# A change to a kernel

A Trainium2 kernel in Tile. Each change is traced through the code before it is run; then its result is given, and at the end why.

## The inputs

From the reference program:

~~~python
D_MODEL = 1024
BATCH = 1
SEQ = 256
DEPTH = 2
GRID_W = 64
CTX_LEN = 256
CONV_DIM = 256
CONV_GROUPS = 4
CONV_K = 3
POOL_DIM = 256
POOL_WINDOWS = (2, 4, 8, 16)
N_POOL = 4
POOL_GROUP_DIM = POOL_DIM // N_POOL
HEAD_DIM = 64
GQA_HEADS = 4
GQA_KV_HEADS = 2
GQA_DIM = GQA_HEADS * HEAD_DIM
GQA_SCALE = HEAD_DIM ** -0.5
MLA_HEADS = 4
MLA_NOPE_DIM = 64
MLA_ROPE_DIM = 32
MLA_QK_DIM = MLA_NOPE_DIM + MLA_ROPE_DIM
MLA_V_DIM = 64
MLA_Q_RANK = 256
MLA_KV_RANK = 128
MLA_DIM = MLA_HEADS * MLA_V_DIM
MLA_SCALE = MLA_QK_DIM ** -0.5
IN_LAYOUT = (("conv", 3 * CONV_DIM), ("pool", POOL_DIM), ("gqa_q", GQA_HEADS * HEAD_DIM),
             ("gqa_kv", 2 * GQA_KV_HEADS * HEAD_DIM), ("mla_q", MLA_Q_RANK), ("mla_kv", MLA_KV_RANK),
             ("mla_kr", MLA_ROPE_DIM))
D_IN = 3 * CONV_DIM + POOL_DIM + GQA_HEADS * HEAD_DIM + 2 * GQA_KV_HEADS * HEAD_DIM + MLA_Q_RANK + MLA_KV_RANK + MLA_ROPE_DIM
D_MIX = CONV_DIM + POOL_DIM + GQA_DIM + MLA_DIM
TOP_K = 2
~~~

The reference program's inputs, by name, type and shape:

~~~text
x: float32 [1, 256, 1024]
c: float32 [1, 1024]
ctx: float32 [1, 256, 1024]
c_ctx: float32 [1024]
w_mod: float32 [2, 1024, 6144]
b_mod: float32 [2, 6144]
norm1: float32 [2, 1024]
norm2: float32 [2, 1024]
w_in: float32 [2, 1024, 1952]
conv_w: float32 [2, 3, 256]
w_pool: float32 [2, 4, 64, 64]
pool_scale: float32 [2, 256]
gqa_q_norm: float32 [2, 64]
gqa_k_norm: float32 [2, 64]
mla_q_norm: float32 [2, 256]
mla_kv_norm: float32 [2, 128]
mla_w_uq: float32 [2, 256, 384]
mla_w_uk: float32 [2, 128, 256]
mla_w_uv: float32 [2, 128, 256]
mla_qk_q_norm: float32 [2, 96]
mla_qk_k_norm: float32 [2, 96]
w_out: float32 [2, 1024, 1024]
w_router: float32 [1024, 16]
b_router: float32 [16]
w_gate: float32 [2, 16, 1024, 1024]
w_up: float32 [2, 16, 1024, 1024]
w_down: float32 [2, 16, 1024, 1024]
~~~

## The kernel

This version passes the check below. Parts that the changes do not touch are left out, as marked.

~~~python
from contextlib import ExitStack
import numpy as np
import concourse.bass as bass
import concourse.tile as tile
from concourse import mybir
from concourse.bass import ds
from concourse._compat import with_exitstack
F32 = mybir.dt.float32
I32 = mybir.dt.int32
FR = mybir.dt.float32r
BF = mybir.dt.bfloat16
AF = mybir.ActivationFunctionType
ALU = mybir.AluOpType
AX = mybir.AxisListType
PSUM = bass.MemoryType.PSUM
ET = mybir.EngineType
D = 1024
EPS = 1e-6
GRID_W = 64
NE = 16
UNIT = 4096
NU = 11
BIG = 1e30
MAGIC = float(0x5F3759DF - 2 ** 31)
C_ID = 0
C_TRI = 128
C_IT = 256
C_GC, C_GS, C_MC, C_MS = 384, 448, 512, 544
C_RC = 576
C_E16 = 1088
C_E4 = 1104
C_II = 1108
C_AV = 1124
C_SW = 1132
C_PG = 1140
C_DT = 1144
C_W = 1400
def const_table():
    return np.stack([const_layer(0), const_layer(1)])
def const_layer(layer):
    c = np.zeros((128, C_W), np.float32)
    p = np.arange(128)
    c[:, C_ID:C_ID + 128] = np.eye(128, dtype=np.float32)
    c[:, C_TRI:C_TRI + 128] = (p[:, None] < p[None, :])
    c[:, C_IT:C_IT + 128] = -(p % (64 if layer else 32))[None, :]
    tok = np.arange(256)
    row = (tok // GRID_W).astype(np.float32)
    col = (tok % GRID_W).astype(np.float32)
    for rot, oc, os_ in ((64, C_GC, C_GS), (32, C_MC, C_MS)):
        n = rot // 4
        inv = np.power(np.float32(10000.0), -np.arange(n, dtype=np.float32) / np.float32(n)).astype(np.float32)
        ang = np.concatenate([row[:, None] * inv, col[:, None] * inv], axis=-1).astype(np.float32)
        for o, f in ((oc, np.cos), (os_, np.sin)):
            t = f(ang).astype(np.float32).reshape(2, 128, rot // 2)
            c[:, o:o + rot] = t.transpose(1, 0, 2).reshape(128, rot)
    t = np.arange(256)
    for ch in range(2):
        for half in range(2):
            w = (2, 4, 8, 16)[2 * ch + half]
            cnt = np.clip(t + w // 2, 0, 256) - np.clip(t - w // 2, 0, 256)
            c[64 * half:64 * half + 64, C_RC + 256 * ch:C_RC + 256 * ch + 256] = (1.0 / cnt)[None, :]
    c[:, C_E16:C_E16 + 16] = (16 - np.arange(16))[None, :]
    c[:, C_E4:C_E4 + 4] = (4 - np.arange(4))[None, :]
    c[:, C_II:C_II + 16] = (64 if layer else 32) * np.arange(16)[None, :]
    for i in range(4):
        for k in range(2):
            c[:, C_AV + 2 * i + k] = 128 * i + p + 1 if layer else 2 * (128 * i + p) + k + 1
    c[:, C_SW:C_SW + 6] = 1.0 / 64
    c[:, C_SW + 6] = 1.0 / 256
    c[:, C_SW + 7] = 1.0 / 128
    c[:, C_PG] = p // 32
    c[:, C_PG + 1] = p // 32 - 4
    if layer:
        c[:, C_DT:C_DT + 256] = 1 + np.arange(256)[None, :]
    else:
        c[:, C_DT:C_DT + 256] = 4096 + 128 * np.arange(256)[None, :] + (p - p // 32 + 4)[:, None]
    return c
ROLES = [
# ... lines 79 to 83 left out
DEPTH = 4
@with_exitstack
def dit_moe_kernel(ctx: ExitStack, tc, x, c, cctx_tok, c_ctx, w_mod, b_mod, norm1, norm2, w_in, conv_w, w_pool,
# ... lines 87 to 89 left out
    V, S, PE, G, SP = nc.vector, nc.scalar, nc.tensor, nc.gpsimd, nc.sync
    pool = ctx.enter_context(tc.tile_pool(name="main", bufs=1))
    dram = ctx.enter_context(tc.tile_pool(name="dram", bufs=1, space=bass.MemoryType.DRAM))
    psum = ctx.enter_context(tc.tile_pool(name="psum", bufs=1, space=PSUM))
    units = [pool.tile([128, UNIT], F32, name=f"u{i}", tag=f"u{i}") for i in range(NU)]
    x0 = pool.tile([128, 2, D], F32, name="x0")
    x1 = [pool.tile([128, D], F32, name=f"x{k + 2}", tag=f"x{k + 2}") for k in range(2)]
    gen = [0]
    def fresh(u, dt):
        gen[0] += 1
        units[u] = pool.tile([128, UNIT], dt, name=f"u{u}_{gen[0]}", tag=f"u{u}")
        return units[u]
    def fresh_x(k, dt):
        gen[0] += 1
        x1[k] = pool.tile([128, D], dt, name=f"x{k + 2}_{gen[0]}", tag=f"x{k + 2}")
        return x1[k]
    def X(i):
        return x0[:, i] if i < 2 else x1[i - 2]
    ident = pool.tile([128, 128], F32, name="ident")
    st = pool.tile([128, 64], F32, name="st")
    ab = pool.tile([128, 2, 2, 8], F32, name="ab")
    W = pool.tile([128, 3712], F32, name="W")
    wuq = W[:, 2688:3456].rearrange("p (k n) -> p k n", k=2)
    m_dram = dram.tile([2, 2, 6 * D], F32, name="m_dram")
    h2d = dram.tile([512 * 4, 256], F32, name="h2d")
    yd = dram.tile([4096 + 256 * 128, 256], F32, name="yd")
    hd = dram.tile([16 * 128, 256], F32, name="hd")
    def bank(tag="b", name="ps"):
        return psum.tile([128, 512], F32, name=name, tag=tag, bufs={"b": 2, "c": 2, "t": 2, "o": 1, "mod": 1}[tag])
    turn = [0]
    def bank2(name="ps"):
        turn[0] += 1
        return bank("bc"[turn[0] % 2], name=name)
    def bcast_row(src, n):
        return bass.AP(tensor=src.tensor, offset=src.offset, ap=[[0, 128], [1, n]])
    def rsqrt(y, v, hv, t):
        V.tensor_scalar(t.bitcast(I32), v.bitcast(I32), 1, None, op0=ALU.logical_shift_right)
        V.tensor_scalar(y.bitcast(I32), t.bitcast(I32), -1.0, MAGIC, op0=ALU.mult, op1=ALU.add)
        V.tensor_scalar(hv, v, 0.5, None, op0=ALU.mult)
        for _ in range(3):
            V.tensor_tensor(t, y, y, op=ALU.mult)
            V.tensor_tensor(t, t, hv, op=ALU.mult)
            V.scalar_tensor_tensor(y, t, 1.5, y, op0=ALU.subtract, op1=ALU.mult)
    def rsqrt1(y, v, hv, t):
        V.tensor_scalar(t.bitcast(I32), v.bitcast(I32), 1, None, op0=ALU.logical_shift_right)
        V.tensor_scalar(y.bitcast(I32), t.bitcast(I32), -1.0, MAGIC, op0=ALU.mult, op1=ALU.add)
        V.tensor_scalar(hv, v, 0.5, None, op0=ALU.mult)
        for _ in range(3):
            V.scalar_tensor_tensor(t, y, hv, y, op0=ALU.mult, op1=ALU.mult)
            V.scalar_tensor_tensor(y, t, 1.5, y, op0=ALU.subtract, op1=ALU.mult)
    def stats(i, n=1):
        return st[:, i:i + n]
    ctx.enter_context(tc.manual_schedule(engines={ET.SP}))
    big = []
    def big_load(dst, src):
        i = SP.dma_start(dst, src)
        if len(big) >= DEPTH:
            tc.add_manual_dep(i.ins, big[-DEPTH].ins.name,
                              mybir.DependencyInfo(mybir.DependencyClass.Sync, mybir.DependencyReason.DATA),
                              reason="bounded number of loads in flight")
        big.append(i)
    def cond(craw, sc):
        SP.dma_start(craw[:, 0], c.rearrange("o (p j) -> p (o j)", j=8))
        SP.dma_start(craw[:, 1], c_ctx.rearrange("(p j) -> p j", j=8))
        V.memset(sc, 0.0)
        for v in range(2):
            S.activation(sc[:, :, v], craw[:, v], AF.Silu)
        return sc
    def cond_at(a, b):
        return cond(W[:, a:a + 16].rearrange("p (v j) -> p v j", v=2), W[:, b:b + 256].rearrange("p (j m) -> p j m", j=8))
    sc0 = cond_at(3328, 3456)
    S.dma_start(ident, cst[0, :, C_ID:C_ID + 128])
    def mod_range(L, cc, stage, ureg, sc, after=None):
        m = ureg[:, 0:512]
        nm = None if cc == 1 else ureg[:, 512:1024]
        for v in range(2):
            S.dma_start(m[v::32, :], b_mod[L, 2048 * cc:2048 * cc + 2048].rearrange("(g n) -> g n", g=4))
            if cc == 0:
                S.dma_start(nm[64 + v::32, :], norm1[L].rearrange("(h n) -> h n", h=2))
            elif cc == 2:
                S.dma_start(nm[v:64:32, :], norm2[L].rearrange("(h n) -> h n", h=2))
        ps = bank("mod", name="psm")
        for j in range(8):
            t = stage[j % len(stage)]
            big_load(t, w_mod[L, :, 2048 * cc:2048 * cc + 2048].rearrange("(p j) n -> p j n", j=8)[:, j])
            for g in range(4):
                PE.matmul(ps[32 * g:32 * g + 32, :], sc[:, j, :], t[:, 512 * g:512 * g + 512],
                          start=(j == 0), stop=(j == 7), tile_position=(0, 32 * g))
            if after is not None:
                after(j)
        V.tensor_tensor(m, ps, m, op=ALU.add)
        if cc == 0:
            V.scalar_tensor_tensor(m[64:128], m[64:128], 1.0, nm[64:128], op0=ALU.add, op1=ALU.mult)
            pc = bank("mod", name="pc")
            pick = ident.rearrange("p (q h n) -> p h q n", q=2, h=2)[:, :, :, 0:2]
            for j in range(4):
                PE.matmul(pc[:, 8 * j:8 * j + 8], m[:, 128 * j:128 * j + 128], pick, start=True, stop=True)
            V.tensor_copy(ab.rearrange("p q v (h j) -> p (q v) h j", h=2), pc[:, 0:32].rearrange("p (j h w) -> p w h j", h=2, w=4))
        else:
            if cc == 2:
                V.scalar_tensor_tensor(m[0:64], m[0:64], 1.0, nm[0:64], op0=ALU.add, op1=ALU.mult)
            for v in range(2):
                G.dma_start(m_dram[L, v, 2048 * cc:2048 * cc + 2048].rearrange("(g n) -> g n", g=4), m[v::32, :])
    def mod_bc(dst, L, v, q):
        G.dma_start(dst, bcast_row(m_dram[L, v, 1024 * q:1024 * q + 1024], 1024))
    def layer_consts(L):
        R = ROLES[L]
        SM = units[R["SM"]]
        o = [C_W]
        def sm(n):
            a = SM[:, o[0]:o[0] + n]
            o[0] += n
            assert o[0] <= UNIT
            return a
        k = {}
        CS = k["CS"] = SM[:, 0:C_W]
# ... lines 206 to 240 left out
        CS, gg, gm, Cg, Sg, Cm, Sm = (K[n] for n in ("CS", "gg", "gm", "Cg", "Sg", "Cm", "Sm"))
# ... lines 242 to 257 left out
    def load_win(L, which, h):
        R = ROLES[L]
        wv = w_in[L].rearrange("(j p) n -> p j n", p=128)
        lo = (1024 if which == "A" else 0) + 512 * h
        n = min(512, 1952 - lo)
        t = units[R[which][h]][:, 0:8 * n].rearrange("p (j n) -> p j n", j=8)
        for q in range(2):
            big_load(t[:, 4 * q:4 * q + 4], wv[:, 4 * q:4 * q + 4, lo:lo + n])
        return t
    def attn_layer(L, K, win_a, mid, prefetch, combine):
        last = L == 1
        R = ROLES[L]
        strm = [0, 0, 1, 1]
        CS = K["CS"]
        nlat = 1 if last else 2
        NQ = 256 * nlat
# ... lines 274 to 277 left out
        XH = [W[:, 0:1024], W[:, 1024:2048]]
        order = [0, 1] if last else [1, 0]
        def split(h, l, src, eng):
            i = S.copy(h, src)
            eng.tensor_tensor(l, src, h.bitcast(F32), op=ALU.subtract)
            return i
        wring, slot = [], [0]
        def set_ring(ts):
            wring[:] = [t.rearrange("p (q n) -> p q n", q=2) for t in ts]
        if last:
            t = fresh(R["B"][0], FR)
            set_ring([t[:, 1024 * k:1024 * k + 1024] for k in range(4)])
        def follow(i, before):
            if before is not None:
                tc.add_manual_dep(i.ins, before.ins.name,
                                  mybir.DependencyInfo(mybir.DependencyClass.NoSync, mybir.DependencyReason.SCHED_ONLY),
                                  reason="the first stream goes ahead")
        def wslot(src):
            k = slot[0] % len(wring)
            slot[0] += 1
            n = int(np.prod(src.shape[1:]))
            h, l = (wring[k][:, q, 0:n] for q in range(2))
            if len(src.shape) == 3:
                h, l = (a_.rearrange("p (j n) -> p j n", j=src.shape[1]) for a_ in (h, l))
            i = split(h, l, src, V)
            if last and slot[0] <= 4:
                follow(i, combine.after)
            return h, l
        early = []
        if last:
            early = [wslot(win_a[0][:, j, 0:512]) for j in range(3)]
        scaled = None
        for s in order:
            for i in (2 * s, 2 * s + 1):
                scr = combine(i)
                follow(S.activation(scr, X(i), AF.Square, accum_out=stats(i)), scaled)
                V.tensor_scalar(stats(4 + i), stats(i), 1.0 / D, EPS, op0=ALU.mult, op1=ALU.add)
            k = 2 * s
            rsqrt(stats(8 + k, 2), stats(4 + k, 2), stats(12 + k, 2), stats(16 + k, 2))
            for i in (2 * s, 2 * s + 1):
                S.activation(XH[i % 2], X(i), AF.Copy, scale=stats(8 + i))
            ts = slice(256 * s, 256 * s + 256)
            for jh in range(4):
                pt = bank("t", name="pt")
                for jj in range(2):
                    for i in range(2):
                        PE.transpose(pt[:, 256 * jj + 128 * i:256 * jj + 128 * i + 128], XH[i][:, 128 * (2 * jh + jj):128 * (2 * jh + jj) + 128], ident)
                for jj in range(2):
                    j = 2 * jh + jj
                    o_ = units[R["CT"]][:, 256 * j:256 * j + 256] if last else raw[:, j, ts]
                    src = pt[:, 256 * jj:256 * jj + 256]
                    if not last:
                        (S.copy if jj else V.tensor_copy)(o_, src)
                    else:
                        V.tensor_scalar(o_, src, ab[:, 1, s, j:j + 1], ab[:, 0, s, j:j + 1], op0=ALU.mult, op1=ALU.add)
                        scaled = split(HTh[:, j, ts], HTl[:, j, ts], o_, G)
        if not last:
            set_ring([fresh_x(k, FR) for k in range(2)])
            early = [wslot(win_a[0][:, j, 0:512]) for j in range(2)]
            for j in range(8):
                for s in order:
                    o_ = raw[:, j, 256 * s:256 * s + 256]
                    A, B = ab[:, 1, s, j:j + 1], ab[:, 0, s, j:j + 1]
# ... lines 341 to 344 left out
                split(HTh[:, j], HTl[:, j], raw[:, j], G)
        def mm3(ps, xh, xl, yh, yl, first, end):
            PE.matmul(ps, xh, yh, start=first, stop=False)
            PE.matmul(ps, xh, yl, start=False, stop=False)
            PE.matmul(ps, xl, yh, start=False, stop=end)
        if last:
            ZL = units[R["ZA"]][:, 0:2 * 928].rearrange("p (t n) -> p t n", t=2)
            ZC = units[R["ZA"]][:, 1856:1856 + 832].rearrange("p (t n) -> p t n", t=2)
        else:
            ZL = units[R["ZA"]][:, 0:4 * 928].rearrange("p (t n) -> p t n", t=4)
        def zp(s, a, b):
            if last and s == 1:
                lo = a - 256 if a < 512 else a - 512
                return ZC[:, 0:2, lo:lo + b - a]
            return ZL[:, 2 * s:2 * s + 2, a:b]
        def za(i, a, b):
            return zp(i // 2, a, b)[:, i % 2]
        QQ, KK = units[R["QQ"]], units[R["KK"]]
        QG = QQ[:, 0:2 * NQ].rearrange("p (k t) -> p k t", k=2)
        KG = QQ[:, 2 * NQ:2 * NQ + 512]
        QM = QQ[:, 2 * NQ + 512:6 * NQ + 512].rearrange("p (h t) -> p h t", h=4)
        if last:
            KM = QQ[:, 2048:4096].rearrange("p (h t) -> p h t", h=4)
            VM = units[R["ZA"]][:, 2688:3712].rearrange("p (t n) -> p t n", t=4)
        else:
            KM = KK[:, 0:2048].rearrange("p (h t) -> p h t", h=4)
            VM = KK[:, 2048:3072].rearrange("p (t n) -> p t n", t=4)
        PPu = units[R["PP"]]
        QKM = PPu[:, 0:1536].rearrange("p (t h d) -> p t h d", t=2, d=96)
        KM2 = PPu[:, 1536:3072].rearrange("p (t h d) -> p t h d", t=2, d=96)
        QN = PPu[:, 3072:3840].rearrange("p (t h d) -> p t h d", t=2, d=64)
        MT = W[:, 0:768].rearrange("p (k t c) -> p k t c", k=3, t=2)
        SQ = W[:, 768:1536].rearrange("p (t h d) -> p t h d", t=2, d=64)
# ... lines 378 to 380 left out
        def proj(tiles, seg, tags):
            kvonly = last and tiles[0] >= 2
            lo, hi = [(256, 512), (160, 416)][seg] if kvonly else [(0, 512), (0, 416)][seg]
            pss = [bank(t_) for t_ in tags]
            for j in range(8):
                wh, wl = early.pop(0) if early else wslot(win_a[seg][:, j, lo:hi])
                for i, ps in zip(tiles, pss):
                    ti = slice(128 * i, 128 * i + 128)
                    mm3(ps[:, 0:hi - lo], HTh[:, j, ti], HTl[:, j, ti], wh, wl, j == 0, j == 7)
            for i, ps in zip(tiles, pss):
                evac(i, seg, ps[:, 96:256] if kvonly and seg else ps)
# ... lines 392 to 532 left out
        TC = 256 * nlat
        ns = nlat
        CT = units[R["CT"]][:, 0:8 * TC].rearrange("p (k t) -> p k t", k=8)
        o = [8 * TC if last else 0]
        def cv(n):
            a = units[R["CV"]][:, o[0]:o[0] + n]
            o[0] += n
            return a
# ... lines 541 to 544 left out
        def sv(a):
            return a.rearrange("p (s t) -> p s t", s=ns)
# ... lines 547 to 549 left out
        def zt(ch):
            ps = bank("b")
            for jq in range(2):
                wh, wl = wslot(win_b[ch // 4][:, 4 * jq:4 * jq + 4, 128 * (ch % 4):128 * (ch % 4) + 128])
                for jj in range(4):
                    j = 4 * jq + jj
                    mm3(ps[:, 0:TC], wh[:, jj], wl[:, jj], HTh[:, j, 0:TC], HTl[:, j, 0:TC], j == 0, j == 7)
            return ps
        def v2(ps):
            return ps[:, 0:TC].rearrange("p (s t) -> p s t", s=ns)
# ... lines 560 to 595 left out
        for s0, nk in ([(0, 4)] if last else [(2, 2), (0, 4)]):
            NK = 128 * nk
            ksl = slice(128 * s0, 128 * s0 + NK)
            cq, ncq = pst[s0 // 2][:, 8], pst[s0 // 2][:, 9]
            for hp in range(4):
                po = bank("o", name="po")
                PTs = [PTb[(2 * hp + hh) % 4] for hh in range(2)]
                for hh in range(2):
                    h = 2 * hp + hh
                    pos = 2 * (h % 2) + h // 2 if h < 4 else h
                    for qt in range(2):
# ... lines 607 to 618 left out
                        P = Pb[n % 3][:, 0:NK]
# ... lines 620 to 670 left out
        for n, i in enumerate(ts):
# ... lines 672 to 686 left out
            ss, vv, rr = stats(i), stats(4 + i), stats(8 + i)
            S.activation((x1[0][:, 512:1024] if last else W[:, 2048:2560]).bitcast(BF), X(i), AF.Square, accum_out=ss)
            V.tensor_tensor(h2, X(i), A2[v], op=ALU.mult)
            for jh in range(2):
# ... lines 691 to 696 left out
            V.tensor_scalar(vv, ss, 1.0 / D, EPS, op0=ALU.mult, op1=ALU.add)
            rsqrt1(rr, vv, stats(12 + i), stats(16 + i))
            V.scalar_tensor_tensor(lg[:, n], plog[:, 16 * i:16 * i + 16], rr, lb[:, v], op0=ALU.mult, op1=ALU.add)
            def shift(before, i=i, h2=h2, rr=rr, v=v, n=n):
                V.scalar_tensor_tensor(h2, h2, rr, B2[v], op0=ALU.mult, op1=ALU.add)
                if not last:
                    S.dma_start(h2d[512 * i:512 * i + 512].rearrange("(p g) f -> p (g f)", g=4), h2)
            choose(n, lg[:, n], shift)
            if n == 1 and not last:
                prefetch(2)
        prefetch(4)
        r = finish(lambda: prefetch(5))
        hold.__exit__(None, None, None)
        return r
    def read_counts(cnt, most):
        return nc.values_load_multi_w_load_instructions(cnt[0:1, 0:NE + 1], min_val=0, max_val=most)[1]
    def router(L, K, ts, H2):
        NT = len(ts)
        SL = 64 if L else 32
        I = 128 * NT // SL
        I0 = 4
        CS = K["CS"]
        SM = units[ROLES[L]["SM"]]
        o = [2424 if L else C_W]
        def ru(*shape):
            n = int(np.prod(shape))
            a = SM[:, o[0]:o[0] + n]
            o[0] += n
            assert o[0] <= 3843
            if len(shape) == 1:
                return a
            nm = "abcd"[:len(shape)]
            return a.rearrange("p (%s) -> p %s" % (" ".join(nm), " ".join(nm)), **dict(zip(nm, shape)))
# ... lines 730 to 736 left out
        den, ohh = ru(NT), ru(NT, 2, I)
        e4, e16 = CS[:, C_E4:C_E4 + 4], CS[:, C_E16:C_E16 + 16]
        av = CS[:, C_AV:C_AV + 2 * 4].rearrange("p (t k) -> p k t", k=2)
        gwt = st[:, 32:32 + 2 * NT].rearrange("p (k t) -> p k t", k=2)
        if L:
            ohw = ru(2, NT, 16)
            sp = x1[0][:, 0:512].rearrange("p (w k n) -> p w k n", w=2, k=2)
            M1, M2 = ([ru(2, 128), sp[:, w]] for w in range(2))
            OH = W[:, 3584:3616].rearrange("p (t e) -> p t e", e=16)
            pos1 = W[:, 3616:3648].rearrange("p (t e) -> p t e", e=16)
            keep = fresh_x(1, FR)
            iota1 = keep[:, 512:768]
            V.tensor_copy(iota1, CS[:, C_DT:C_DT + 256])
            XT = [W[:, 2048 + 512 * k:2560 + 512 * k].rearrange("p (i j t) -> p i j t", i=2, j=8) for k in range(2)]
            OHG = [keep[:, 768 + 128 * k:896 + 128 * k].rearrange("p (c s) -> p c s", c=2) for k in range(2)]
        else:
# ... lines 753 to 756 left out
            cf, key, cmax = ru(16), ru(16), ru(1)
        def select(e, pair, k):
            for c in range(2):
                V.tensor_scalar(OHG[k][:, c], iota1[:, 64 * pair:64 * pair + 64].bitcast(F32), pos1[:, c, e:e + 1],
                                OH[:, c, e:e + 1], op0=ALU.is_equal, op1=ALU.mult)
        def gather(k):
            pg = bank("mod", name="pg")
            for i in range(2):
                for c_ in range(2):
                    for g in range(4):
                        PE.matmul(pg[32 * g:32 * g + 32, 256 * i:256 * i + 256],
                                  OHG[k][:, c_, 32 * i:32 * i + 32].bitcast(F32), H2[c_][:, 256 * g:256 * g + 256],
                                  start=(c_ == 0), stop=(c_ == 1), tile_position=(0, 32 * g))
            return pg
        def spread(k, pg):
            for i in range(2):
                V.transpose(out=XT[k][:, i], in_=pg[:, 256 * i:256 * i + 256].rearrange("p (q j) -> p j q", j=8))
        MG = 1.5 * 2.0 ** 23 * SL
# ... lines 775 to 778 left out
        cnt_i = st[:, 40:57].bitcast(I32)
        def first_max(src, wts, dst, tmp, n, k, op=ALU.is_equal):
            m, m2 = ms[:, n, 2 * k:2 * k + 1], ms[:, n, 2 * k + 1:2 * k + 2]
            V.tensor_reduce(m, src, axis=AX.X, op=ALU.max)
            V.scalar_tensor_tensor(tmp, src, m, wts, op0=ALU.is_equal, op1=ALU.mult)
            V.tensor_reduce(m2, tmp, axis=AX.X, op=ALU.max)
            V.tensor_scalar(dst, tmp, m2, None, op0=op)
        def choose(n, lg, shift):
# ... lines 787 to 846 left out
            for k in range(2):
                PE.matmul(pb, M1[n][:, k], M2[n][:, k], start=(n == k == 0), stop=(n == NT - 1 and k == 1))
            if not L and n < NT - 1:
                gate_weights(n)
        def gate_weights(n):
            V.tensor_scalar(s[:, n], s[:, n], 0.5, 0.5, op0=ALU.mult, op1=ALU.add)
            V.tensor_tensor(pr2[:, :, n], oh[:, :, n], s[:, None, n].to_broadcast([128, 2, 16]), op=ALU.mult)
            V.tensor_reduce(gwt[:, :, n], pr2[:, :, n], axis=AX.X, op=ALU.add)
            V.tensor_tensor(den[:, n:n + 1], gwt[:, 0, n:n + 1], gwt[:, 1, n:n + 1], op=ALU.add)
            V.reciprocal(den[:, n:n + 1], den[:, n:n + 1])
            V.tensor_scalar(gwt[:, :, n], gwt[:, :, n], den[:, n:n + 1], None, op0=ALU.mult)
        def finish(full):
            if L:
                tvs = W[:, 3328:3456].rearrange("p (w n) -> p w n", w=2)
                V.tensor_copy(tvs, pb.rearrange("p (w n) -> p w n", w=2))
                full()
                return dict(read=lambda: read_counts(cnt_i, 256), tvs=tvs, keep=keep, XT=XT, select=select, gather=lambda k: spread(k, gather(k)))
            ig = W[:, 3328:3392].bitcast(I32)
            isx = W[:, 3392:3648].bitcast(I32)
            ti = tu[:, 2].bitcast(I32)
            def rows_in(dst, src, t):
                V.tensor_scalar(t, src, -1.0, 0.0, op0=ALU.add, op1=ALU.max)
                V.tensor_scalar(t, t, -2, None, op0=ALU.bitwise_and)
                V.tensor_scalar(dst, t, 2.0, CS[:, C_PG:C_PG + 1], op0=ALU.mult, op1=ALU.add)
            ig0 = W[:, 3664:3668].bitcast(I32)
            rows_in(ig0, pb[:, 0::16], ti[:, 0:4])
            V.tensor_copy(cnt_i[:, 16:17], cmax)
            pair = lambda a, b: a[:, None, :].to_broadcast([128, 16, 16]) if b else a.unsqueeze(2).to_broadcast([128, 16, 16])
            P, cmp = (W[:, a:a + 256].rearrange("p (q e) -> p q e", q=16) for a in (1536, 1792))
            rank, tot = W[:, 3668:3684], W[:, 3684:3700]
            eid = W[:, 3648:3664].bitcast(I32)
            V.tensor_tensor(cmp, pair(key, 1), pair(key, 0), op=ALU.is_gt)
            V.tensor_reduce(rank, cmp, axis=AX.X, op=ALU.add)
            V.tensor_scalar(rank, rank, float(SL), None, op0=ALU.mult)
            V.tensor_tensor(P, pair(CS[:, C_II:C_II + 16], 0), pair(rank, 1), op=ALU.is_equal)
            for src, dst, a, b in ((e16, eid, -1.0, 16.0), (cf, cnt_i[:, 0:16], 1.0, 0.0)):
                V.tensor_tensor(cmp, P, pair(src, 1), op=ALU.mult)
                V.tensor_reduce(tot, cmp, axis=AX.X, op=ALU.add)
                V.tensor_scalar(dst, tot, a, b, op0=ALU.mult, op1=ALU.add)
            order = nc.values_load_multi_w_load_instructions(
                eid[0:1, 0:16], engines=(ET.SP,), min_val=0, max_val=15,
                skip_runtime_bounds_check_because="a permutation of the experts")[1]
            pbs = tu[:, 1]
            for i in range(I0):
                V.tensor_tensor(cmp, P, pair(pb[:, 16 * i:16 * i + 16], 1), op=ALU.mult)
                V.tensor_reduce(pbs[:, 16 * i:16 * i + 16], cmp, axis=AX.X, op=ALU.add)
            rows_in(ig, pbs, ti)
            def rows(src, i0, i1, tv, tz):
                n = 16 * (i1 - i0)
                V.tensor_copy(tv, src)
                V.tensor_scalar(tz, tv, 0.0, None, op0=ALU.is_equal)
                V.tensor_tensor(tz, tz, CS[:, C_DT + 16 * i0:C_DT + 16 * i1], op=ALU.mult)
                V.tensor_scalar(tv, tv, 4.0, CS[:, C_PG + 1:C_PG + 2], op0=ALU.mult, op1=ALU.add)
                V.tensor_tensor(isx[:, 16 * i0:16 * i1], tv, tz, op=ALU.add)
            rows(pbs, 0, I0, tu[:, 0], tu[:, 2])
            gate_weights(NT - 1)
            pg = st[:, 24:25]
            V.tensor_copy(pg, CS[:, C_PG:C_PG + 1])
            most = nc.values_load_multi_w_load_instructions(cnt_i[0:1, NE:NE + 1], min_val=0, max_val=512)[1][0]
            with tc.If(most > 32 * I0):
                n = 16 * (I - I0)
                M2b = [W[:, a:a + 2 * n].rearrange("p (k i e) -> p k i e", k=2, e=16)
# ... lines 909 to 925 left out
    class Ring:
        def __init__(self, L):
            self.L = L
            self.uo = ROLES[L]["ring"]
            self.W = {}
            self.n = 0
            self.order = None
        def to(self, n):
            while self.n < min(2 * n, 12 * NE):
                e, k = divmod(self.n, 12)
                nm, h = ("gu"[k % 2], k // 2) if k < 8 else ("d", k - 8)
                at = ds(self.order[e], 1) if self.order and e > 1 else slice(e, e + 1)
                src = dict(g=w_gate, u=w_up, d=w_down)[nm][self.L, at].rearrange("o (p j) n -> p (o j) n", j=8)[:, 2 * h:2 * h + 2, :]
                u, q = divmod(self.n % (2 * NU), 2)
                t = units[self.uo[u]].rearrange("p (q j n) -> p q j n", q=2, j=2)
                big_load(t[:, q], src)
                for jj in range(2):
                    self.W[e, nm, 2 * h + jj] = t[:, :, jj] if nm == "g" else t[:, q, jj]
                self.n += 1
    def keep_warm(tag, n):
        ps = bank(tag, name="warm")
        for _ in range(n):
            PE.matmul(ps[:, 0:128], ident, ident, start=True, stop=True)
    def gate_up(ring, e, xTs, pss, between=None, warm=None, lag=0):
        n = len(xTs)
        for _, k, j in sorted((j + lag * k, k, j) for k in range(n) for j in range(8)):
            if j == 6 and k == 0 and warm is not None:
                warm(6)
            w = ring.W[e, "g", j]
            for g in range(4):
                PE.matmul(pss[k][32 * g:32 * g + 32, :], xTs[k][:, j, :], w[:, :, 256 * g:256 * g + 256],
                          start=(j == 0), stop=(j == 7), tile_position=(0, 32 * g))
            if j == 3 and k == n - 1 and between is not None:
                between()
    def swiglu(ps, sg, hT):
        i = S.activation(sg, ps[:, 0:256], AF.Silu)
        V.tensor_tensor(sg, sg, ps[:, 256:512], op=ALU.mult)
        V.transpose(out=hT, in_=sg.rearrange("p (q j) -> p j q", j=8))
        return i
    def moe0(r, ring, tail, tables, late):
        order, ig0, ig, isx, gwt, pg, at = (r[n] for n in ("order", "ig0", "ig", "isx", "gwt", "pg", "at"))
        counts = []
        ring.order = order
        XG = [W[:, 256 * k:256 * k + 256] for k in range(4)]
        XT = [W[:, 1024 + 256 * k:1280 + 256 * k].rearrange("p (j t) -> p j t", j=8) for k in range(2)]
        HP = W[:, 1536:2048].rearrange("p (j t) -> p j t", j=8)
        HT = [HP[:, :, 0:32], HP[:, :, 32:64]]
# ... lines 973 to 975 left out
        SG = W[:, 3072:3328]
# ... lines 977 to 981 left out
        after = []
        def gather(src, ic, b):
            G.indirect_dma_start(out=XG[b], out_offset=None, in_=src,
                                 in_offset=bass.IndirectOffsetOnAxis(ap=ic, axis=0))
        def scatter(dst, ic, src):
            return G.indirect_dma_start(out=dst, out_offset=bass.IndirectOffsetOnAxis(ap=ic, axis=0), in_=src,
                                        in_offset=None)
        def tr(dst, src):
            V.transpose(out=dst, in_=src.rearrange("p (q j) -> p j q", j=8))
        def put(y, src, dst, ic):
            S.copy(y, src)
            G.memset(spacer, 0.0)
            i = scatter(dst, ic, y)
            for o_ in scat:
                tc.declare_no_dep(i.ins, o_.ins, reason="rows of other slots")
            scat.append(i)
        def down_x(e, hT, ic, tag, y=SG):
            pd = bank(tag, name="pd")
            for j in range(8):
                w = ring.W[e, "d", j]
                for g in range(4):
                    PE.matmul(pd[32 * g:32 * g + 32, 0:256], hT[:, j, :], w[:, 256 * g:256 * g + 256],
                              start=(j == 0), stop=(j == 7), tile_position=(0, 32 * g))
            put(y, pd[:, 0:256], yd, ic)
        def gi(i, e):
            return ig[:, 16 * i + e:16 * i + e + 1]
        def si(i, e):
            return isx[:, 16 * i + e:16 * i + e + 1]
        def rest_up(e):
            def body(it):
                V.tensor_scalar(it_[:, 1:2], it_[:, 0:1], 3, 2, op0=ALU.logical_shift_right, op1=ALU.logical_shift_left)
                V.tensor_scalar(it_[:, 2:3], it_[:, 1:2], 2044.0, pg, op0=ALU.min, op1=ALU.add)
                gather(h2d, it_[:, 2:3], 3)
                tr(XT[0], XG[3])
                ps = bank("o", name="psg")
                gate_up(ring, e, [XT[0]], [ps])
                S.activation(SG, ps[:, 0:256], AF.Silu)
                V.tensor_tensor(SG, SG, ps[:, 256:512], op=ALU.mult)
                G.dma_start(hd[ds(it * 128, 128), :], SG)
            return body
        def rest_down(e):
            def body(it):
                G.dma_start(SG, hd[ds(it * 128, 128), :])
                tr(XT[0], SG)
                down_x(e, XT[0], it_[:, 0:1], "o")
            return body
        def gu(e, ts, hs, tags):
            pss = [bank2("psg") if t_ is None else bank(t_, name="psg") for t_ in tags]
            gate_up(ring, e, [XT[t] for t in ts], pss, lag=2)
            for ps, h in zip(pss, hs):
                after[:] = [swiglu(ps, SGs[h], HT[h])]
        def fetch(e):
            for i in range(3):
                gather(h2d, gi(i, e) if e else ig0[:, i:i + 1], i)
        def spread():
            for i in range(3):
                tr(XT[i], XG[i])
        def dn(e, i, tag):
            down_x(e, HT[i], si(i, e), tag, Ys[i])
        def rest(e, f):
            with tc.For_i(4, (counts[e] + 31) // 32, 1) as it:
                V.tensor_copy(it_[:, 0:1], isx[:, ds(it * 16 + e, 1)])
                f(e)(it)
        fetch(0)
        spread()
        for e in range(NE):
            with tc.manual_schedule():
# ... lines 1049 to 1057 left out
                with tc.If(v > 64, **({"label": f"more{e}"} if e else {})) as cmp:
# ... lines 1059 to 1062 left out
                    with tc.If(v > 96, label=f"most{e}"):
                        tr(XT[0], XG[3])
                        gu(e, [0], [3], ["mod"])
                        with tc.If(v > 128):
                            rest(e, rest_up)
                            rest(e, rest_down)
                        dn(e, 3, "mod")
                    dn(e, 2, "o")
                with cmp.Else():
                    dn(e, 1, "t")
                if e + 1 < NE:
                    spread()
                else:
                    tables()
            ring.to(6 * e + 6 + NU)
            if e == NE - 2:
                tail()
        u7, u4, u1, u10 = (units[u] for u in (7, 4, 1, 10))
        g2b = [u7[:, 3072:4096], u4[:, 3072:4096]]
        for k in range(2):
            SP.dma_start(g2b[k], bcast_row(m_dram[0, k, 5120:6144], 1024))
        Yt = [u.rearrange("p (k f) -> p k f", k=2) for u in (u7[:, 0:2048], u4[:, 0:2048], u1[:, 0:2048], u10[:, 2048:4096])]
        tmp = [u7[:, 2048:3072], u4[:, 2048:3072], u1[:, 2048:3072], u1[:, 3072:4096]]
        def loads(j):
            todo = {1: (0, 1, 2, 3), 3: (4,)}.get(j, ())
            for i in todo:
                if i == 4:
                    late()
                else:
                    SP.dma_start(Yt[i], yd[1024 * i:1024 * i + 1024].rearrange("(p k g) f -> p k (g f)", k=2, g=4))
        mod_range(1, 1, [units[0][:, 2048 * q:2048 * q + 2048] for q in range(2)], W[:, 2688:3200],
                  cond_at(2304, 2048), loads)
        def combine(i):
            t = tmp[i]
            S.activation(t, Yt[i][:, 0], AF.Copy, scale=gwt[:, 0, at[i]:at[i] + 1])
            V.scalar_tensor_tensor(t, Yt[i][:, 1], gwt[:, 1, at[i]:at[i] + 1], t, op0=ALU.mult, op1=ALU.add)
            V.tensor_tensor(t, t, g2b[i // 2], op=ALU.mult)
            V.tensor_tensor(X(i), X(i), t, op=ALU.add)
            return t
        combine.after = after[0]
        return combine
    def moe1(r, ring):
        tvs, keep, XT, select, gather = (r[n] for n in ("tvs", "keep", "XT", "select", "gather"))
        counts = []
        iota1 = keep[:, 512:768].bitcast(F32)
        OHT = [keep[:, 256 * k:256 * k + 256] for k in range(2)]
        yt = fresh_x(0, FR)
        Yh, Yl = yt[:, 0:512], yt[:, 512:1024]
        HT = [x0[:, 1, 512 * k:512 * k + 512].rearrange("p (j t) -> p j t", j=8) for k in range(2)]
        Yx = W[:, 2560:3072]
        SG = W[:, 3072:3328]
        g2b = x0[:, 0, 0:512]
        acc = [[bank2("acc") for h in range(2)] for c_ in range(2)]
        for c_ in range(2):
            for h in range(2):
                PE.matmul(acc[c_][h], ident, x0[:, c_, 512 * h:512 * h + 512], start=True, stop=False)
        for h in range(2):
            src = m_dram[1, 0, 5120 + 512 * h:5632 + 512 * h]
            SP.dma_start(g2b[64 * h:64 * h + 64], bass.AP(tensor=src.tensor, offset=src.offset, ap=[[0, 64], [1, 512]]))
        ring.to(NU)
        def gu(e, k, ts, between=None):
            pss = [bank("o" if k else "t", name="psg") for _ in ts]
            warm = (lambda n: keep_warm("mod", n)) if e + 1 == NE and not k and not ts[0] else None
            gate_up(ring, e, [XT[k][:, i] for i in ts], pss, between, warm)
            if warm is not None:
                warm(8)
            for ps, i in zip(pss, ts):
                swiglu(ps, SG, HT[k][:, :, 32 * i:32 * i + 32])
        def down(e, pair, k):
            c = slice(16 * pair + e, 16 * pair + e + 1)
            V.tensor_scalar(OHT[k], iota1, tvs[:, 0, c], None, op0=ALU.is_equal)
            pd = bank("o", name="pd")
            for j in range(8):
                w = ring.W[e, "d", j]
                for h in range(2):
                    PE.matmul(pd[64 * h:64 * h + 64, :], HT[k][:, j, :], w[:, 512 * h:512 * h + 512],
                              start=(j == 0), stop=(j == 7), tile_position=(0, 64 * h))
            V.scalar_tensor_tensor(Yx, pd, tvs[:, 1, c], g2b, op0=ALU.mult, op1=ALU.mult)
            if not k:
                S.copy(Yh, Yx)
                V.tensor_tensor(Yl, Yx, Yh.bitcast(F32), op=ALU.subtract)
        def combine(oht, ys, end=False):
            for y in ys:
                for c_ in range(2):
                    for h in range(2):
                        q = slice(64 * h, 64 * h + 64)
                        PE.matmul(acc[c_][h], oht[q, 128 * c_:128 * c_ + 128], y[q, :], start=False,
                                  stop=(end and y is ys[-1]))
        def more(v, pair, f, **label):
            with tc.If(v > 64 * pair, **label):
                f(pair)
                if pair < 3:
                    more(v, pair + 1, f)
        select(0, 1, 1)
        for e in range(NE):
            with tc.manual_schedule():
                def extra(pair):
                    if pair > 1:
                        select(e, pair, 1)
                    gather(1)
                    gu(e, 1, [0])
                    with tc.If(v > 64 * pair + 32):
                        gu(e, 1, [1])
                    down(e, pair, 1)
                    combine(OHT[1].bitcast(F32), [Yx])
                V.memset(HT[0][:, :, 32:64], 0.0)
                if e:
                    tc.mark_branch_hint_location(f"half{e}", counts[e] > 32, engines=[ET.PE])
                gu(e, 0, [0], (lambda: combine(OHT[0], [Yh, Yl])) if e else None)
                if not e:
                    counts.extend(r["read"]())
                v = counts[e]
                with tc.If(v > 32, **({"label": f"half{e}"} if e else {})):
                    tc.mark_branch_hint_location(f"pair{e}", v > 64, engines=[ET.PE])
                    gu(e, 0, [1])
                    more(v, 1, extra, label=f"pair{e}")
                if e + 1 < NE:
                    select(e + 1, 0, 0)
                    select(e + 1, 1, 1)
                    gather(0)
                down(e, 0, 0)
                if e + 1 == NE:
                    keep_warm("mod", 6)
                    combine(OHT[0], [Yh, Yl], True)
            ring.to(6 * e + 6 + NU)
        fu = units[ROLES[1]["ring"][0]]
        for c_ in range(2):
            for h in range(2):
                t = fu[:, 1024 * c_ + 512 * h:1024 * c_ + 512 * h + 512]
                (V.tensor_copy if h else S.copy)(t, acc[c_][h])
                S.dma_start(out[0, 128 * c_:128 * c_ + 128, 512 * h:512 * h + 512], t)
    MB = units[7][:, 3072:4096]
    def load_x(i):
        src = x[0, 128 * i:128 * i + 128, :] if i < 2 else cctx_tok[0, 128 * i - 256:128 * i - 128, :]
        SP.dma_start(X(i), src)
    def halves(*us):
        return [units[u][:, 2048 * q:2048 * q + 2048] for u in us for q in range(2)]
# ... lines 1200 to 1208 left out
    def mid0():
        st0[1] = load_win(0, "B", 1)
        mod_range(0, 1, halves(5), MB, sc0)
    def mid0b():
        st0[0] = load_win(0, "B", 0)
        mod_range(0, 2, halves(5), MB, sc0)
    def mid1():
        stage = [x0.rearrange("p a n -> p (a n)"), halves(5)[1]]
        for cc in (0, 2):
            mod_range(1, cc, stage, MB, sc0)
        return [st0[0], st0[1]]
    def load_out(L):
        R = ROLES[L]
        wo = []
        for h in range(2):
            t = units[R["O"][h]].rearrange("p (k n) -> p k n", k=8)
            big_load(t, w_out[L].rearrange("(k p) n -> p k n", p=128)[:, :, 512 * h:512 * h + 512])
            wo.append(t)
        return wo
    def mid2():
        wo = load_out(0)
        for i in (2, 3, 0, 1):
            load_x(i)
        return wo
# ... lines 1233 to 1235 left out
    def tail0():
        st1["K"] = layer_consts(1)
        st1["A"] = [load_win(1, "A", 0)]
# ... lines 1239 to 1242 left out
    def late_b():
        st1[0] = load_win(1, "B", 0)
# ... lines 1245 to 1247 left out
_INS = ['x', 'c', 'ctx', 'c_ctx', 'w_mod', 'b_mod', 'norm1', 'norm2', 'w_in', 'conv_w', 'w_pool', 'pool_scale',
        'gqa_q_norm', 'gqa_k_norm', 'mla_q_norm', 'mla_kv_norm', 'mla_w_uq', 'mla_w_uk', 'mla_w_uv',
        'mla_qk_q_norm', 'mla_qk_k_norm', 'w_out', 'w_router', 'b_router', 'w_gate', 'w_up', 'w_down']
_OUTS = [((1, 256, 1024), 'float32')]
def kernel(**inputs):
# ... lines 1253 to 1259 left out
    for name in _INS + ['cst']:
        a = const_table() if name == 'cst' else _np.ascontiguousarray(inputs[name])
        arrays[f"in_{name}_dram"] = a
        args.append(nc.dram_tensor(f"in_{name}_dram", a.shape, _mybir.dt.from_np(a.dtype), kind="ExternalInput").ap())
    for i, (shape, dtype) in enumerate(_OUTS):
        dt = _mybir.dt.from_np(_np.dtype(dtype))
        args.append(nc.dram_tensor(f"out_{i}_dram", shape, dt, kind="ExternalOutput").ap())
# ... lines 1267 to 1272 left out
~~~

## The check

Each version is built for the chip and then run in the instruction-level simulator with its race detector on. The run must end, and the outputs must be finite and agree with the reference within bounds. A version can fail by a data race, a semaphore race, a deadlock, NaN or inf, wrong values, a read of memory that it has not written, or a refusal by the build. The simulator fills memory that was never written with NaN and refuses most reads of bytes that still belong to an earlier tile. Tile gives a tile its slot at its first write; tiles of one tag take their slots in the order in which the code first writes them, while other ready work may be reordered; a deadlock over slots is found when the kernel is built. The race detector takes semaphore waits and drains, with what follows from them, as order. Queue order serves between TensorE's matmuls and transposes, except in the row-tile case below; on another engine it does not order a compute instruction's write after an earlier compute instruction's read, whatever the distance. It also counts as data races, when nothing orders them, two engines on one PSUM bank and 32-partition quadrant, reads included; two matmuls from different row tiles of one tiling mode into one bank and quadrant; and two Pool instructions in which different Q7 cores both read or both write the same 16 partitions, the cores being counted from each operand's start partition. A wait on an engine's compute instruction covers its earlier compute instructions. Most reads of SBUF or PSUM bytes last written under another tensor's name are refused, padding included.

## Change 1, to the kernel above

~~~diff
--- before.py
+++ after.py
@@ -34,7 +34,8 @@
 C_SW = 1132
 C_PG = 1140
 C_DT = 1144
-C_W = 1400
+C_RK = 1400
+C_W = 1416
 def const_table():
     return np.stack([const_layer(0), const_layer(1)])
 def const_layer(layer):
@@ -62,6 +63,8 @@
     c[:, C_E16:C_E16 + 16] = (16 - np.arange(16))[None, :]
     c[:, C_E4:C_E4 + 4] = (4 - np.arange(4))[None, :]
     c[:, C_II:C_II + 16] = (64 if layer else 32) * np.arange(16)[None, :]
+    q = np.arange(16)
+    c[:, C_RK:C_RK + 16] = np.where(q < 2, q, np.where(q % 2 == 0, 1 + q // 2, 17 - q // 2))[None, :]
     for i in range(4):
         for k in range(2):
             c[:, C_AV + 2 * i + k] = 128 * i + p + 1 if layer else 2 * (128 * i + p) + k + 1
@@ -129,7 +132,12 @@
         for _ in range(3):
             V.tensor_tensor(t, y, y, op=ALU.mult)
             V.tensor_tensor(t, t, hv, op=ALU.mult)
-            V.scalar_tensor_tensor(y, t, 1.5, y, op0=ALU.subtract, op1=ALU.mult)
+            i = V.scalar_tensor_tensor(y, t, 1.5, y, op0=ALU.subtract, op1=ALU.mult)
+        return i
+    def behind(i, before):
+        tc.add_manual_dep(i.ins, before.ins.name,
+                          mybir.DependencyInfo(mybir.DependencyClass.NoSync, mybir.DependencyReason.SCHED_ONLY),
+                          reason="the first stream goes ahead")
     def rsqrt1(y, v, hv, t):
         V.tensor_scalar(t.bitcast(I32), v.bitcast(I32), 1, None, op0=ALU.logical_shift_right)
         V.tensor_scalar(y.bitcast(I32), t.bitcast(I32), -1.0, MAGIC, op0=ALU.mult, op1=ALU.add)
@@ -307,13 +315,14 @@
         if last:
             early = [wslot(win_a[0][:, j, 0:512]) for j in range(3)]
         scaled = None
+        normed = None
         for s in order:
             for i in (2 * s, 2 * s + 1):
-                scr = combine(i)
+                scr = combine(i, normed) if last else combine(i)
                 follow(S.activation(scr, X(i), AF.Square, accum_out=stats(i)), scaled)
                 V.tensor_scalar(stats(4 + i), stats(i), 1.0 / D, EPS, op0=ALU.mult, op1=ALU.add)
             k = 2 * s
-            rsqrt(stats(8 + k, 2), stats(4 + k, 2), stats(12 + k, 2), stats(16 + k, 2))
+            normed = rsqrt(stats(8 + k, 2), stats(4 + k, 2), stats(12 + k, 2), stats(16 + k, 2))
             for i in (2 * s, 2 * s + 1):
                 S.activation(XH[i % 2], X(i), AF.Copy, scale=stats(8 + i))
             ts = slice(256 * s, 256 * s + 256)
@@ -877,8 +886,7 @@
             eid = W[:, 3648:3664].bitcast(I32)
             V.tensor_tensor(cmp, pair(key, 1), pair(key, 0), op=ALU.is_gt)
             V.tensor_reduce(rank, cmp, axis=AX.X, op=ALU.add)
-            V.tensor_scalar(rank, rank, float(SL), None, op0=ALU.mult)
-            V.tensor_tensor(P, pair(CS[:, C_II:C_II + 16], 0), pair(rank, 1), op=ALU.is_equal)
+            V.tensor_tensor(P, pair(CS[:, C_RK:C_RK + 16], 0), pair(rank, 1), op=ALU.is_equal)
             for src, dst, a, b in ((e16, eid, -1.0, 16.0), (cf, cnt_i[:, 0:16], 1.0, 0.0)):
                 V.tensor_tensor(cmp, P, pair(src, 1), op=ALU.mult)
                 V.tensor_reduce(tot, cmp, axis=AX.X, op=ALU.add)
@@ -1092,10 +1100,12 @@
                     SP.dma_start(Yt[i], yd[1024 * i:1024 * i + 1024].rearrange("(p k g) f -> p k (g f)", k=2, g=4))
         mod_range(1, 1, [units[0][:, 2048 * q:2048 * q + 2048] for q in range(2)], W[:, 2688:3200],
                   cond_at(2304, 2048), loads)
-        def combine(i):
+        def combine(i, before=None):
             t = tmp[i]
             S.activation(t, Yt[i][:, 0], AF.Copy, scale=gwt[:, 0, at[i]:at[i] + 1])
-            V.scalar_tensor_tensor(t, Yt[i][:, 1], gwt[:, 1, at[i]:at[i] + 1], t, op0=ALU.mult, op1=ALU.add)
+            j = V.scalar_tensor_tensor(t, Yt[i][:, 1], gwt[:, 1, at[i]:at[i] + 1], t, op0=ALU.mult, op1=ALU.add)
+            if before is not None:
+                behind(j, before)
             V.tensor_tensor(t, t, g2b[i // 2], op=ALU.mult)
             V.tensor_tensor(X(i), X(i), t, op=ALU.add)
             return t
@@ -1138,7 +1148,7 @@
                     PE.matmul(pd[64 * h:64 * h + 64, :], HT[k][:, j, :], w[:, 512 * h:512 * h + 512],
                               start=(j == 0), stop=(j == 7), tile_position=(0, 64 * h))
             V.scalar_tensor_tensor(Yx, pd, tvs[:, 1, c], g2b, op0=ALU.mult, op1=ALU.mult)
-            if not k:
+            if not k and e + 1 < NE:
                 S.copy(Yh, Yx)
                 V.tensor_tensor(Yl, Yx, Yh.bitcast(F32), op=ALU.subtract)
         def combine(oht, ys, end=False):
@@ -1167,23 +1177,26 @@
                     combine(OHT[1].bitcast(F32), [Yx])
                 V.memset(HT[0][:, :, 32:64], 0.0)
                 if e:
-                    tc.mark_branch_hint_location(f"half{e}", counts[e] > 32, engines=[ET.PE])
-                gu(e, 0, [0], (lambda: combine(OHT[0], [Yh, Yl])) if e else None)
+                    tc.mark_branch_hint_location(f"half{e}", counts[e] > (64 if e + 1 == NE else 32), engines=[ET.PE])
+                gu(e, 0, [0, 1] if e + 1 == NE else [0], (lambda: combine(OHT[0], [Yh, Yl])) if e else None)
                 if not e:
                     counts.extend(r["read"]())
                 v = counts[e]
-                with tc.If(v > 32, **({"label": f"half{e}"} if e else {})):
-                    tc.mark_branch_hint_location(f"pair{e}", v > 64, engines=[ET.PE])
-                    gu(e, 0, [1])
-                    more(v, 1, extra, label=f"pair{e}")
+                if e + 1 == NE:
+                    more(v, 1, extra, label=f"half{e}")
+                else:
+                    with tc.If(v > 32, **({"label": f"half{e}"} if e else {})):
+                        tc.mark_branch_hint_location(f"pair{e}", v > 64, engines=[ET.PE])
+                        gu(e, 0, [1])
+                        more(v, 1, extra, label=f"pair{e}")
                 if e + 1 < NE:
                     select(e + 1, 0, 0)
                     select(e + 1, 1, 1)
                     gather(0)
                 down(e, 0, 0)
                 if e + 1 == NE:
-                    keep_warm("mod", 6)
-                    combine(OHT[0], [Yh, Yl], True)
+                    keep_warm("mod", 2)
+                    combine(OHT[0].bitcast(F32), [Yx], True)
             ring.to(6 * e + 6 + NU)
         fu = units[ROLES[1]["ring"][0]]
         for c_ in range(2):
~~~

### Trace

1. The hunks in order.
 - `C_RK = 1400`, `C_W = 1416`: the table gains 16 columns, and `CS = SM[:, 0:C_W]`, the `o = [C_W]` bases and the `cst` shape follow.
 - `const_layer` fills `C_RK` with a pattern over q = 0..15.
 - `rsqrt` returns its last instruction, and `behind` adds a NoSync edge.
 - `attn_layer` passes `normed` to `combine` in the last layer.
 - `finish`: `rank` is no longer multiplied by SL, and `P` compares it with `C_RK` instead of `C_II`.
 - `moe0.combine(i, before=None)` places one VectorE instruction behind `before`.
 - `moe1.down`: no `Yh`/`Yl` split for e = 15, k = 0.
 - `moe1` loop, e = 15: `gu(e, 0, [0, 1])` runs unconditionally (two "t" banks), `more` carries label `half15`, two warm matmuls replace six, and the last combine uses `OHT[0].bitcast(F32)` with `Yx`.

2. Offsets. `const_table` builds arrays of width `C_W`, and the DRAM tensor takes `a.shape`, so source and slice widen together. The router of layer 0 starts at `C_W` = 1416 and therefore misses columns 1400..1415. Layer 1 keeps its literal 2424. Whether `layer_consts` places anything that ends past 2424, and how close the layer 0 sum comes to `assert o[0] <= 3843`, depends on lines left out; neither total can be formed. Nothing printed shows a violation.

3. What values does `rank` take? `cmp[q, e] = key[e] > key[q]`, from `V.tensor_tensor(cmp, pair(key, 1), pair(key, 0), op=ALU.is_gt)`, where `pair(a, 1)` varies along e and `pair(a, 0)` along q. Reducing the last axis gives `rank[q]`, the number of strictly larger keys. The element itself is never counted, so the value lies in 0..15. With distinct keys the ranks are a permutation of 0..15, as the string "a permutation of the experts" requires.

4. Before the change, `rank * SL == SL * q` selected, for slot q, the expert of rank q. All 16 slots found one expert. Now slot q selects the expert whose rank equals `C_RK[q]`. The table must therefore be a permutation of 0..15.

5. Evaluate `np.where(q < 2, q, np.where(q % 2 == 0, 1 + q // 2, 17 - q // 2))`.
 - q = 0, 1: 0, 1.
 - q = 2, 4, 6, 8, 10, 12, 14: 2, 3, 4, 5, 6, 7, 8.
 - q = 3: 17 - 1 = 16. q = 5: 15. q = 7: 14. q = 9: 13. q = 11: 12. q = 13: 11. q = 15: 17 - 7 = 10.
 The value 16 appears and 9 does not. No rank can equal 16, by step 3. So slot 3 matches no expert, and the expert of rank 9 is in no slot.

6. Follow slot 3. Its row of `P` is all zero, so `tot` is 0. For `eid`, 0 * -1.0 + 16.0 = 16, beyond the declared `max_val=15`; the run-time bounds check is skipped. `Ring.to` with e = 3 uses `ds(self.order[e], 1)` on layer 0, so the address is one expert past the layer. As `w_gate` has a layer axis in front, that address should fall on layer 1's first expert and is inside the DRAM tensor. For the count, 0 * 1.0 + 0.0 = 0. `pbs` for that slot is 0, so `rows` sets `tz` to 1 and sends the indices to `C_DT`, 4096 and above: spare rows of `yd`, not token rows.

7. Follow the expert of rank 9. `pbs[:, 16*i + q]` is built as the sum over e of `P[q, e] * pb[.., e]`. No q selects it, so its positions enter neither `ig` nor `isx`. Can another path write its rows? `scatter` in `put` takes `si(i, e)` from `isx`, and `rest` copies `isx` too. The branch for `most > 32 * I0` is partly left out, but its printed `M2b` concerns later slots per expert; nothing printed there restores a missing row of `P`. The fixed `ig0` path serves e = 0 only, by `gi(i, e) if e else ig0[:, i:i + 1]`.

8. Do those rows get read? `loads` reads `yd[1024 * i:1024 * i + 1024]` for i = 0..3, which is all of rows 0..4095: 512 tokens, two choices, four row groups. In the printed lines only scatters write `yd`; no initialisation of it is visible. There are 1024 choices over 16 experts, 64 on average, so the rank 9 expert having no token is implausible. Its choices' rows are never written, hold NaN, and arrive in `Yt`. `combine` then runs `S.activation(t, Yt[i][:, 0], AF.Copy, scale=...)` or the `scalar_tensor_tensor` on `Yt[i][:, 1]`: the product is NaN, and it is added into `X(i)`. From there it reaches the layer 1 attention and the output.

9. Could the swapped order be harmless otherwise? Slots 0 and 1 keep ranks 0 and 1, which suits the static `slice(e, e + 1)` for e ≤ 1 in `Ring.to`. The other slots carry matching `eid`, `cnt_i` and `pbs`, as all three use the same `P`. The fault is confined to 16 standing where 9 should be covered.

10. Scheduling edges. `normed` is None in the first trip of `order`; in layer 1 the second trip passes the first stream's last `rsqrt` instruction. `behind` runs from an earlier VectorE instruction to a later one, so no cycle arises. Layer 0's `combine` is called with one argument, as before.

11. Layer 1's last expert. `gather(0)` at e = 14 fills both halves, because `spread` loops i over 0 and 1, so `XT[0][:, 1]` is written. `pss` takes two "t" tiles against bufs 2, first written in order k = 0, k = 1. With n = 2, `between` fires at j = 3, k = 1 and `warm(6)` at j = 6, k = 0. Unselected slots have zero columns, hence zero silu products. `memset` of `HT[0][:, :, 32:64]` is overwritten by the second `swiglu`; both are tracked VectorE accesses.

12. Final combine. `Yx` is F32, written by `down(15, 0, 0)` after any `extra`. `OHT[0].bitcast(F32)` mirrors the form in `extra`, and each `acc[c_][h]` sees only row half h here, so no bank is shared between row tiles. `ys[-1]` is `Yx`, so `stop` is set. The hint label `half15` is paired with the `more` condition `v > 64`.

13. Weighing. The rank table fault is independent of schedule. The build has no cause in the printed lines to refuse it; the unseen space sums remain a small risk. Slot 3 itself ends finite. The forecast is that NaN surfaces when the layer 0 combine consumes `yd` rows that the dropped expert should have written; a report naming the unwritten read, or merely wrong values, is the lesser possibility.

Verdict before the run: it produces NaN or inf (chance of passing: 3 in 100).

### Result

The version produced NaN or inf.

~~~text
NonfiniteError: yd_83 has 20480 nan elements, 7.8125%
~~~

## Trying a fix

Steps 5 to 8 found it. The message's 20480 NaN elements, 7.8125% of 262144, fit one 1024-row `yd` load of 256 columns: 80 rows, or 20 choices in four row groups, belonging to rank 9. The repair must make `C_RK` a permutation of 0..15.

~~~diff
--- before.py
+++ after.py
@@ -65,5 +65,5 @@
     c[:, C_II:C_II + 16] = (64 if layer else 32) * np.arange(16)[None, :]
     q = np.arange(16)
-    c[:, C_RK:C_RK + 16] = np.where(q < 2, q, np.where(q % 2 == 0, 1 + q // 2, 17 - q // 2))[None, :]
+    c[:, C_RK:C_RK + 16] = np.where(q < 2, q, np.where(q % 2 == 0, 1 + q // 2, 16 - q // 2))[None, :]
     for i in range(4):
         for k in range(2):
~~~

With 16 - q // 2, odd slots 3 to 15 take ranks 15 down to 9, even slots keep 2 to 8, and slots 0 and 1 stay. Each expert is scattered once, so the loads find written rows. Space totals do not move. The run stopped in layer 0's output, so the new scheduling edge and the last expert's two-bank path may still hide a fault; the printed lines show none. Chance of passing: 85 in 100.

The patched version passed the check.

The run confirms that restoring a permutation of 0..15 removes the NaN, and that the outputs then agree with the reference within bounds in the simulator; the patched version was not run on a chip. The patch cures the fault and gives up nothing of the change. The literal 2424, the old `C_W` plus 1024, stayed as `C_W` grew; whether layer 1's constants reach past it depends on left-out lines.

## Why change 1 failed

The rule comes from the code: `P` gives every expert a slot only if the table compared with `rank` is a permutation of the ranks 0 to 15. Before the change, `C_II` against `rank * SL` covered every rank, because both sides were the same multiple of 0 to 15.

A chip would be harmed too, by the code: the rows that no scatter wrote hold whatever DRAM held, one expert's contribution is lost, and slot 3 gets expert index 16.

The trace in hindsight. Step 5 decided it, by evaluating all sixteen entries; steps 6 to 8 carried it to the unwritten `yd` rows. One false point, shared by step 8, which carries the NaN through `Yt` and `combine` to the output: step 13 has NaN surface "when the layer 0 combine consumes `yd` rows"; the message names `yd_83` itself, likely at the load in `loads`, before `combine` runs.

The result settles step 8's doubt whether the dropped expert had tokens: it had some in the block that the message reports. Step 7's remark on the `most > 32 * I0` branch and step 2's space totals rested on left-out lines. Step 6's address of expert 16 drew no message.

The layer 1 edits of steps 11 and 12 were not tested by the failure, but the patched version contains them unchanged and passes.

To carry over. When a table sets the order of slots and every item must get one, write out every entry and check that it is a permutation of the values it is compared with. Then follow any missing value to the rows that only its slot would write.
